# A change to a kernel

A Trainium2 kernel in Tile. Each change is traced through the code before it is run; then its result is given, and at the end why.

## The inputs

From the reference program:

~~~python
D_MODEL = 1024
BATCH = 1
SEQ = 512
DEPTH = 1
HEAD_DIM = 64
NSA_HEADS = 8
NSA_KV_HEADS = 2
SWA_HEADS = 8
SWA_KV_HEADS = 2
N_HEADS = NSA_HEADS + SWA_HEADS
MIX_WIDTH = N_HEADS * HEAD_DIM
CMP_LEN = 32
CMP_STRIDE = 16
CMP_HIDDEN = 128
SEL_LEN = 64
N_SEL = 16
NSA_WINDOW = 512
NSA_Q_BLOCK = 64
SWA_WINDOW = 128
SWA_Q_BLOCK = 128
D_FF = 2816
CONV_W = 3
PLE_DIM = 256
RMS_EPS = 1e-6
NEG_INF = -1e30
FORCE_BONUS = 1e6
NSA_Q_W = NSA_HEADS * HEAD_DIM
NSA_KV_W = NSA_KV_HEADS * HEAD_DIM
NSA_GATE_W = 3 * NSA_HEADS
SWA_Q_W = SWA_HEADS * HEAD_DIM
SWA_KV_W = SWA_KV_HEADS * HEAD_DIM
IN_SPLITS = [NSA_Q_W] + [NSA_KV_W] * 6 + [NSA_GATE_W, SWA_Q_W, SWA_KV_W, SWA_KV_W]
IN_WIDTH = sum(IN_SPLITS)
IN_SPLIT_POINTS = [int(v) for v in np.cumsum(IN_SPLITS)[:-1]]
kernel_name = 'hybrid_nsa_swa_sink_convffn_block'
_drawn_inputs = setup_inputs
def setup_inputs(seed: int = 0) -> dict:
    key = jax.random.key(seed)
    ks = jax.random.split(key, 24)
    f32 = jnp.float32
    L = DEPTH
    def nrm(k, shape, scale):
        return jax.random.normal(k, shape, f32) * scale
    def gain(k):
        return 1.0 + 0.02 * jax.random.normal(k, (L, D_MODEL), f32)
    return {
        'x': nrm(ks[0], (BATCH, SEQ, D_MODEL), 1.0),
        'p': nrm(ks[1], (DEPTH, BATCH, SEQ, PLE_DIM), 1.0),
        'attn_pre_g': gain(ks[2]),
        'w_in': nrm(ks[3], (L, D_MODEL, IN_WIDTH), D_MODEL ** -0.5),
        'cmp_pe_k': nrm(ks[4], (L, CMP_LEN, HEAD_DIM), 0.02),
        'cmp_w1_k': nrm(ks[5], (L, CMP_LEN * HEAD_DIM, CMP_HIDDEN), (CMP_LEN * HEAD_DIM) ** -0.5),
        'cmp_w2_k': nrm(ks[6], (L, CMP_HIDDEN, HEAD_DIM), CMP_HIDDEN ** -0.5),
        'cmp_pe_v': nrm(ks[7], (L, CMP_LEN, HEAD_DIM), 0.02),
        'cmp_w1_v': nrm(ks[8], (L, CMP_LEN * HEAD_DIM, CMP_HIDDEN), (CMP_LEN * HEAD_DIM) ** -0.5),
        'cmp_w2_v': nrm(ks[9], (L, CMP_HIDDEN, HEAD_DIM), CMP_HIDDEN ** -0.5),
        'sinks': nrm(ks[10], (L, SWA_HEADS), 1.0),
        'w_o': nrm(ks[11], (L, MIX_WIDTH, D_MODEL), MIX_WIDTH ** -0.5),
        'attn_post_g': gain(ks[12]),
        'mlp_pre_g': gain(ks[13]),
        'w_gate_up': nrm(ks[14], (L, D_MODEL, 2 * D_FF), D_MODEL ** -0.5),
        'conv_w': nrm(ks[15], (L, CONV_W, D_FF), CONV_W ** -0.5),
        'conv_b': nrm(ks[16], (L, D_FF), 0.01),
        'w_down': nrm(ks[17], (L, D_FF, D_MODEL), D_FF ** -0.5),
        'mlp_post_g': gain(ks[18]),
        'w_ple': nrm(ks[19], (L, PLE_DIM, D_MODEL), PLE_DIM ** -0.5),
        'w_ple_gate': nrm(ks[20], (L, D_MODEL, D_MODEL), D_MODEL ** -0.5),
    }
def setup_inputs(seed=0):
    import zlib
    import numpy as np
    out = dict(_drawn_inputs(seed))
    spreads = {}
    factors = {'cmp_pe_k': 8.0,
     'cmp_pe_v': 6.058,
     'attn_post_g': 3.629,
     'mlp_pre_g': 3.42,
     'conv_b': 23.411,
     'mlp_post_g': 18.652}
    for name, (base, spread) in spreads.items():
        noise = np.random.default_rng([zlib.crc32(name.encode()), seed]).standard_normal(out[name].shape)
        drawn = base * np.exp(spread * noise) if base else spread * noise
        out[name] = __import__('jax').numpy.asarray(drawn.astype(out[name].dtype))
    for name, factor in factors.items():
        out[name] = (out[name] * factor).astype(out[name].dtype)
    return out
~~~

## The kernel

This version passes the check below. Parts that the changes do not touch are left out, as marked.

~~~python
from bisect import insort
from contextlib import contextmanager
import numpy as np
import concourse.bass as bass
import concourse.tile as tile
from concourse import mybir
F32 = mybir.dt.float32
F32R = mybir.dt.float32r
I32 = mybir.dt.int32
AF = mybir.ActivationFunctionType
ALU = mybir.AluOpType
P = 128
T = 512
D = 1024
KC = D // P
NFF = 22
NQT = T // P
HD = 64
NCMP = 32
EPS = 1e-6
BIG = 1e34
SLOPES = [float(np.float32(2.0 ** (-(h + 1) / 2.0))) for h in range(16)]
C_GPRE, C_GPOST, C_GMLP, C_GMPOST = 0, 8, 16, 24
C_CW = 32
C_CB = C_CW + 3 * NFF
C_SINK = C_CB + NFF
C_PEK = C_SINK + 8
C_PEV = C_PEK + 16
NCOL = C_PEV + 16
URGENT = -100000
FILL = 100000
LATE = 200000
SLOTS = {"u": 26, "kn": 4, "p": 6, "pt": 3, "tt": 2, "wh": 6}
BANK = [dict(C="mm", D="mm", U="t", V="t"), dict(C="s", D="o", U="s", V="s"), dict(U="mm", V="mm", C="t", D="t", C1="s", D1="o")]
TTAG = ["p"] * 4 + ["kn", "tt", "pt"] + ["u"] * 5
# ... lines 36 to 43 stand in the diff
HALF = [slice(h * H, (h + 1) * H) for h in range(2)]
TCARGS = dict(schedule_with_timeline_sim=True)
WARM = 9
EARLY = 5
PAIRS = 2
THIRD = (NCMP + 2 * T) // 3
UNITS = 3
SHIFT = {("l", 4): 0.88, ("pe2", 2): -4.0, ("v", 4): 1.95, ("oe", 3): -1.52, ("e", 3): 1.52, ("s", 4): -0.33,
         ("pm", 2): 1.91, ("pn", 2): -0.47, ("g", 4): 1.14, ("oh", 2): 0.97, ("fe", 3): 0.12, ("rc", 3): -1.18,
         ("gc", 2): 1.04, ("m", 4): 0.11, ("n", 4): -2.1}
ORDER = [(k, g, qt) for k in "ns" for g in range(2) for qt in (3, 0, 2, 1)]
PLE_PS = ["mm", "s", "mm", "s", "mm", "s", "o", "s"]
ETAG = ["pt", "u", "u", "u"]
LATE_PS = ["mm", "s", "mm", "s", "s", "mm", "s", "s"]
CYC = ["s", "o", "t", "t", "s", "mm", "s", "mm"]
class Plan:
    LAG = 0.17
    LAGPE = 0.33
    def __init__(self, rooms):
        self.rooms = rooms
        self.ops = {}
        self.users = {}
        self.busy = {p: [] for p in rooms}
    def held(self, room, token):
        self.users[token] = set()
        self.busy[room].append(token)
    def add(self, name, eng, us, rank, f, after=(), take=(), use=(), land=0.0, beside=None):
        assert name not in self.ops, name
        if rank < 100:
            rank += SHIFT.get((name[0], len(name)), 0.0)
        self.ops[name] = (eng, us, rank, f, [a for a in after if a], list(take), land, beside)
        for _, token in take:
# ... lines 76 to 78 left out
    def order(self, free):
# ... lines 80 to 82 left out
        for t, u in self.users.items():
            for n in u:
                uses.setdefault(n, []).append(t)
        for name, op in ops.items():
            after = set(op[4])
            left[name], since[name] = len(after), 0.0
            for a in after:
                assert a in ops, (name, a)
                then.setdefault(a, []).append(name)
        rank = lambda n: ops[n][2]
        for name in sorted(ops, key=rank):
            if not left[name]:
                todo.setdefault(ops[name][0], []).append(name)
        never = 1e9
        def ready(name):
            t, take = since[name], ops[name][5]
            for room in {r for r, _ in take}:
                k = sum(r == room for r, _ in take)
# ... lines 101 to 105 left out
        while len(out) < len(ops):
# ... lines 107 to 128 left out
            out.append((t, name))
# ... lines 130 to 143 left out
    def emit(self, **free):
        for _, name in self.order(free):
            self.ops[name][3]()
class Block:
    def __init__(self, tc, io, ctx):
# ... lines 149 to 155 left out
        self.rp = en(tc.tile_pool(name="rb", bufs=2))
        self.sp = en(tc.tile_pool(name="s", bufs=4))
        self.tp = en(tc.tile_pool(name="tiny", bufs=2))
        self.dp = en(tc.tile_pool(name="away", bufs=1, space=bass.MemoryType.DRAM))
        self.pp = en(tc.tile_pool(name="ps", bufs=1, space=bass.MemoryType.PSUM))
        self.n = 0
        self.ordered = False
# ... lines 163 to 168 left out
        keep = tc.cur_priority
# ... lines 170 to 173 left out
    def nm(self, s):
        self.n += 1
        return f"{self.phase}_{s}_{self.n}"
    def u(self, shape, dtype=F32, tag="u"):
        return self.up.tile(shape, dtype, tag=tag, name=self.nm("u"), bufs=SLOTS[tag])
# ... lines 179 to 186 left out
    def weight(self, src, n=1024, hi_by="act", lo="dve", tag="wh", early=False, keep=False):
# ... lines 188 to 190 left out
        hi, lw = (self.up.tile([P, n], F32R, tag=t, name=self.nm("wh"), bufs=SLOTS[t]) for t in tags)
        if hi_by == "act":
            h = nc.scalar.activation(hi, raw, AF.Copy)
# ... lines 194 to 197 left out
        if keep:
            self.tc.keep_in_program_order(h)
            self.tc.keep_in_program_order(l)
# ... lines 201 to 205 left out
    def mm3(self, ps, wt, off, x, start, stop, keep=False):
# ... lines 207 to 210 left out
        if keep or self.ordered:
            self.tc.keep_in_program_order(r)
# ... lines 213 to 219 left out
    def gemm(self, *a, **k):
        for _ in self.gemm_steps(*a, **k):
# ... lines 222 to 226 left out
    def rstd_col(self, acc, cname, tag="t"):
# ... lines 228 to 230 left out
        for tb in range(n):
            r = nc.tensor.matmul(ps[:, tb : tb + 1], acc[:, tb * P : (tb + 1) * P], self.ones, start=True, stop=True)
            if tb == 0:
                self.tc.keep_in_program_order(r)
        v = self.tiny([P, n], "rv")
        nc.vector.tensor_scalar(v, ps[:, 0:n], 1.0 / D, EPS, op0=ALU.mult, op1=ALU.add)
# ... lines 237 to 239 left out
    def rstd_row(self, y, cname, copy=True, tag="t"):
        nc = self.nc
        pb = self.ps(tag)
        for tb in range(y.shape[1]):
            r = nc.tensor.transpose(pb[:, tb * P : (tb + 1) * P], y[:, tb : tb + 1].broadcast_to([P, P]), self.ident)
            if tb == 0:
                self.tc.keep_in_program_order(r)
# ... lines 247 to 259 left out
    def load_late(self, dst, src):
        self.tc.keep_in_program_order(self.nc.sync.dma_start(dst, src))
# ... lines 262 to 280 left out
    def col(self, i):
        return self.cols[:, i : i + 1]
    def bias_tables(self):
# ... lines 284 to 306 left out
        nc.vector.tensor_scalar(self.nsink, self.cols[:, C_SINK : C_SINK + 8], -1.0, None, op0=ALU.mult)
# ... lines 308 to 311 left out
    def load_x(self):
# ... lines 313 to 317 left out
        keep = self.tc.keep_in_program_order
        raws = []
        for c in range(KC):
# ... lines 321 to 326 left out
            raws.append((xt, wr))
# ... lines 328 to 334 left out
        for c, (xt, wr) in enumerate(raws):
            g = self.u([P, 2, T], F32R)
            hi, lo = (self.u([P, 408], F32R, "wh") for _ in range(2))
            if c == 0:
                squares(0)
                keep(nc.vector.tensor_scalar(g[:, 0, :], xt, self.col(C_GPRE), None, op0=ALU.mult))
                keep(nc.vector.tensor_copy(hi, wr))
            else:
                keep(nc.scalar.activation(g[:, 0, :], xt, AF.Copy, scale=self.col(C_GPRE + c)))
                keep(nc.scalar.activation(hi, wr, AF.Copy))
            keep(nc.vector.tensor_sub(lo, wr, hi.bitcast(F32)))
            keep(nc.vector.scalar_tensor_tensor(g[:, 1, :], xt, self.col(C_GPRE + c), g[:, 0, :].bitcast(F32),
                                                op0=ALU.mult, op1=ALU.subtract))
            self.wv.append((hi, lo))
            self.xg.append(g)
# ... lines 350 to 353 left out
    def v_natural(self):
# ... lines 355 to 358 left out
        for c in range(KC):
            x = self.xg[c]
            hi, lo = self.wv[c]
            for tb in range(NQT):
                ts = slice(tb * P, (tb + 1) * P)
                o = pv[tb][:, :NV]
# ... lines 365 to 370 left out
        for tb in range(NQT):
            v = self.s([P, T])
            nc.scalar.activation(v[:, :NV], pv[tb][:, :NV], AF.Copy, scale=self.r1c[:, tb : tb + 1])
# ... lines 374 to 377 left out
            self.vs.append(vt)
# ... lines 379 to 381 left out
            nc.vector.reciprocal(self.gate[:, tb, :], e)
    def proj_weight(self, f, lo="dve"):
        return self.weight(self.io["win"][f], lo=lo)
    def proj(self, wt, f=None):
# ... lines 386 to 391 left out
        else:
            nc.vector.scalar_tensor_tensor(v, ps, self.qscale[:, f : f + 1], self.r1b, op0=ALU.mult, op1=ALU.mult)
        t = self.u([P, 2, T], F32R, "tt")
        nc.scalar.activation(t[:, 0, :], v, AF.Copy)
# ... lines 396 to 413 left out
    def compress_in(self, w, c_pe):
# ... lines 415 to 434 left out
        nc.scalar.activation(hi, xf, AF.Copy)
        nc.vector.tensor_sub(lo, xf, hi.bitcast(F32))
        return hi, lo
    def compress(self, hi, lo, w1):
# ... lines 439 to 443 left out
        for half in range(2):
            w1t = self.weight(w1[half], early=True)
            for cc in range(4):
                c = half * 4 + cc
                wh, wl = (w[:, cc * 256 : cc * 256 + 256] for w in w1t)
                nc.tensor.matmul(o, hi[:, c, :], wh, start=c == 0, stop=False)
                nc.tensor.matmul(o, hi[:, c, :], wl, start=False, stop=False)
                nc.tensor.matmul(o, lo[:, c, :], wh, start=False, stop=c == KC - 1)
        rs = self.s([P, 256])
        nc.scalar.activation(rs[:NX], o, AF.Copy)
        return rs
    def compress_hidden(self, rs):
# ... lines 456 to 459 left out
        self.tc.keep_in_program_order(nc.tensor.transpose(pt[:, 0:NX], rs[:NX, 0:128], self.ident[:NX, :NX]))
        nc.tensor.transpose(pt[:, 128 : 128 + NX], rs[:NX, 128:256], self.ident[:NX, :NX])
        ab = self.s([P, 2, NX])
        nc.scalar.activation(ab, pt[:, 0:256].rearrange("p (a n) -> p a n", a=2)[:, :, :NX], AF.Copy)
# ... lines 464 to 470 left out
    def first_q(self, f):
        self.phase = "projq"
        self.ordered = True
        for _ in self.proj_q(self.proj_weight(f), f):
            pass
        self.ordered = False
    def compress_out(self, hk, hv):
# ... lines 478 to 487 left out
        self.tc.keep_in_program_order(nc.tensor.matmul(o, w2[:, 0:128], gk, start=True, stop=True))
        for g in range(2):
            nc.tensor.matmul(pk[0:31, 128 + 64 * g : 192 + 64 * g], gv[:, g, :], w2[:, 128:192], start=True, stop=True)
        for g in range(2):
# ... lines 492 to 495 left out
            nc.vector.tensor_scalar(hi, o[:, g, :], 1.0, None, op0=ALU.mult)
# ... lines 497 to 502 left out
        for i in range(1, 4):
            nc.scalar.activation(self.vc[32 * i : 32 * i + 31], self.vc[0:31].bitcast(F32), AF.Copy)
# ... lines 505 to 507 left out
    def scale_rows(self, ap, col, gate=1.0):
        self.tc.keep_in_program_order(self.nc.gpsimd.tensor_scalar(ap, ap, col, gate, op0=ALU.mult, op1=ALU.mult))
    def score(self, o, lhs, kh, kl):
        keep = self.tc.keep_in_program_order
        keep(self.nc.tensor.matmul(o, lhs, kh, start=True, stop=False))
        keep(self.nc.tensor.matmul(o, lhs, kl, start=False, stop=True))
    def soft(self, dst, src, bias, slope, first, out):
        self.tc.keep_in_program_order(self.nc.vector.tensor_tensor_reduce(
            dst, src, bias, op0=ALU.add, op1=ALU.min, scale=slope, scalar=first, accum_out=out))
    def exp(self, p, nm, sm):
        self.tc.keep_in_program_order(self.nc.scalar.activation(p, p, AF.Exp, bias=nm, scale=-1.0, accum_out=sm))
    def plan_units(self, plan, qready):
        nc, a = self.nc, plan.add
        keep = self.tc.keep_in_program_order
# ... lines 522 to 526 left out
        group = [[] for _ in range(4)]
        for i, (kind, g, qt) in enumerate(units):
# ... lines 529 to 678 left out
            for j, (b, kb) in enumerate(blocks):
# ... lines 680 to 696 left out
                def high(j=j, u=u):
                    t = u["t", j] = self.u([P, 2, T], F32R, "pt")
                    keep(nc.scalar.activation(t[:, 0, :], u["pt", j], AF.Copy))
# ... lines 700 to 711 left out
                def high_c(r, j=j, u=u, i=i, place=place):
                    t = self.pair[i % PAIRS]
                    keep(nc.scalar.activation(place(r, False, t), u["pt", j][32 * r : 32 * r + 32, :P], AF.Copy))
# ... lines 715 to 727 left out
                if b < 2:
                    op(("h", i, j), "ACT", 0.475, y, high, [("t", i, j)], [("P", ("P", i, j))], [("pt", i, j)])
# ... lines 730 to 742 left out
            def out_up(u=u):
                u["up"] = self.s([P, T], F32, "as")
                keep(nc.scalar.activation(u["up"][0:64, :], u["po"][64:128, :], AF.Copy))
# ... lines 746 to 751 left out
            def out_high(u=u, k=k, qt=qt):
                if self.mixt[k] is None:
                    self.mixt[k] = [self.u([P, 2, T], F32R) for _ in range(2)]
                keep(nc.scalar.activation(self.mixt[k][0][:, :, qt * P : (qt + 1) * P], u["of"], AF.Copy))
# ... lines 756 to 766 left out
            group[k].append(i)
# ... lines 768 to 771 left out
    def plan_projections(self, plan, order, due, given):
        nc, io, a = self.nc, self.io, plan.add
        keep = self.tc.keep_in_program_order
        ready = {}
        for n, f in enumerate(order):
# ... lines 777 to 781 left out
            def high(z=z):
                z["w"] = [self.u([P, D], F32R, "wh") for _ in range(2)]
                keep(nc.scalar.activation(z["w"][0], z["raw"], AF.Copy))
# ... lines 785 to 791 left out
            def finish(part, f=f, z=z):
                self.phase = "fill"
                if part == 0:
                    z["v"] = self.s([P, T])
                    if f == 8:
                        keep(nc.vector.tensor_mul(z["v"], z["ps"], self.r1b))
                    else:
                        keep(nc.vector.scalar_tensor_tensor(z["v"], z["ps"], self.qscale[:, f : f + 1], self.r1b,
                                                            op0=ALU.mult, op1=ALU.mult))
                elif part == 1:
                    z["t"] = self.u([P, 2, T], F32R, "tt")
                    keep(nc.scalar.activation(z["t"][:, 0, :], z["v"], AF.Copy))
                else:
                    keep(nc.gpsimd.tensor_sub(z["t"][:, 1, :], z["v"], z["t"][:, 0, :].bitcast(F32)))
# ... lines 806 to 818 left out
            if f in given:
                for t in ("wh", "wl"):
                    plan.held("wh", (t, f))
            else:
                a(("w", f), "SP", 1.5, rank - 100, load, (), [("wr", ("raw", f))], land=2.0)
                a(("wh", f), "ACT", 0.95, 0.9 * n - 1.5, high, [("w", f)], [("wh", ("wh", f)), ("wh", ("wl", f))], [("raw", f)])
                a(("wl", f), "POOL", 2.35, 0.9 * n - 1.3, low, [("wh", f)], (), [("raw", f)])
            for c in range(KC):
                last = c == KC - 1
                a(("f", f, c), "PE", 3 * 0.227, rank + c, lambda c=c, step=step: step(c), [("f", f, c - 1) if c else None if f in given else ("wl", f)],
                  [] if c else [("mm", ("mm", f))], [("wh", f), ("wl", f), ("mm", f)] + ([("xg", j) for j in range(KC)] if last else []))
            for part, (eng, us) in enumerate((("DVE", 0.66), ("ACT", 0.52), ("POOL", 1.25))):
                a(("fe", f, part), eng, us, due[f], lambda part=part, finish=finish: finish(part),
                  [("fe", f, part - 1) if part else ("f", f, KC - 1)],
                  [[("s", ("fv", f))], [("tt", ("ft", f))], []][part],
# ... lines 834 to 839 left out
    def plan_out(self, plan, mixed):
        nc, io, a = self.nc, self.io, plan.add
        keep = self.tc.keep_in_program_order
        self.mo = []
        self.x1 = []
# ... lines 845 to 848 left out
        def high(c, half, tag):
            t = z["w", c, half] = [self.u([P, 4 * P], F32R, tag) for _ in range(2)]
            keep(nc.scalar.activation(t[0], z["raw", c, half], AF.Copy))
# ... lines 852 to 864 left out
        def out(c, first):
            if first == 0 and c % 2 == 0:
                self.mo.append(self.u([P, 2, T]))
            m = self.mo[c // 2][:, c % 2, :]
            if first == 0:
                keep(nc.scalar.activation(m, z["ps", c, 0], AF.Copy))
# ... lines 871 to 878 left out
        for c in range(KC):
            for half in range(2):
                rank = 2000 + 1000 * half + 10 * c
                tag = "tt" if half and c == 0 else "wh"
# ... lines 883 to 885 left out
                a(("oh", c, half), "ACT", 0.53, (9.5, 12.2)[half] + 0.5 * c, lambda c=c, half=half, tag=tag: high(c, half, tag),
# ... lines 887 to 910 left out
    def plan_norm(self, plan, z):
        nc, io, a = self.nc, self.io, plan.add
        keep = self.tc.keep_in_program_order
        mm = nc.tensor.matmul
        phase = "r2"
        at = slice
# ... lines 917 to 927 left out
        def high(key, tags):
            z["w", key] = [self.u([P, D], F32R, t) for t in tags]
            keep(nc.scalar.activation(z["w", key][0], z["raw", key], AF.Copy))
# ... lines 931 to 935 left out
        parts += [(f"up{i}", io["gu"][i], "wr", tags, 16.5 + 0.2 * i if i < NB else 23.0 + 2 * (i - NB))
                  for i, tags in enumerate((("wh", "wh"), ("wh", "wh"), ("tt", "tt"), ("u", "u"), ("wh", "wh"), ("p", "p")))]
        for n, (key, src, room, tags, rank) in enumerate(parts):
# ... lines 939 to 941 left out
            op(("hi", key), "ACT", 0.95, rank, lambda key=key, tags=tags: high(key, tags),
# ... lines 943 to 945 left out
        def back(j):
            self.x1.append(self.u([P, 2, T], F32, "p"))
            keep(nc.sync.dma_start(self.x1[j], io["xT"][:, 2 * j : 2 * j + 2, :]))
        for j in range(4):
            op(("x1", j), "SP", 1.6, 3100 + j, lambda j=j: back(j), [end, ("x1", j - 1) if j else None], [("p", ("x1", j))], land=2.2)
            plan.users["x1", j].add("end")
        e = [None] * 4
        def ple(i):
            ps = z["ple", i] = self.ps(PLE_PS[i])
            wh, wl = z["w", f"ple{i // 4}"]
            xh, xl = z["w", "pT"]
            for k in range(2):
                c, x = at((i % 4 * 2 + k) * P, (i % 4 * 2 + k) * P + P), at(k * T, k * T + T)
                r = mm(ps, wh[:, c], xh[:, x], start=k == 0, stop=False)
                keep(r)
                mm(ps, wl[:, c], xh[:, x], start=False, stop=False)
                mm(ps, wh[:, c], xl[:, x], start=False, stop=k == 1)
        def ple_out(i):
            if i % 2 == 0:
                e[i // 2] = self.u([P, 2, T], F32, ETAG[i // 2])
            keep(nc.scalar.activation(e[i // 2][:, i % 2, :], z["ple", i], AF.Copy))
        for i in range(KC):
# ... lines 968 to 972 left out
            if i % 2:
                op(("ea", i // 2), "SP", 0.8, 3200, lambda j=i // 2: self.e.append(self.away(e[j])),
                   [("pe2", i), ("ea", i // 2 - 1) if i > 1 else None], (), [("e", i // 2)], land=3.0)
        def col():
            z["col"] = self.ps("t")
            for tb in range(NQT):
                keep(mm(z["col"][:, tb : tb + 1], z["sq", 0][:, tb * P : tb * P + P], self.ones, start=True, stop=True))
        def mean():
            z["mean"] = self.tiny([P, NQT], "rv")
            keep(nc.vector.tensor_scalar(z["mean"], z["col"][:, 0:NQT], 1.0 / D, EPS, op0=ALU.mult, op1=ALU.add))
# ... lines 983 to 985 left out
        def row():
            z["row"] = self.ps("t")
            for tb in range(NQT):
                keep(nc.tensor.transpose(z["row"][:, tb * P : tb * P + P], z["root"][:, tb : tb + 1].broadcast_to([P, P]), self.ident))
        op(("col",), "PE", 0.9, 3900, col, [("sa", KC - 1)], [("pt", "col")], [("sq", 0)])
        op(("mean",), "DVE", 0.15, 19.0, mean, [("col",)], (), ["col"])
        op(("root",), "POOL", 1.0, 19.0, root, [("mean",)])
        op(("row",), "PE", 0.5, 3900, row, [("root",)], [("pt", "row")])
        def n1(c):
            m = self.mo[c // 2][:, c % 2, :]
            keep(nc.vector.scalar_tensor_tensor(m, m, self.col(C_GPOST + c), z["row"], op0=ALU.mult, op1=ALU.mult))
        def n2(c):
            x = self.x1[c // 2][:, c % 2, :]
            keep(nc.vector.tensor_add(x, x, self.mo[c // 2][:, c % 2, :]))
        def nh(c):
            self.h2.append(self.u([P, 2, T], F32R))
            keep(nc.scalar.activation(self.h2[c][:, 0, :], self.x1[c // 2][:, c % 2, :], AF.Copy, scale=self.col(C_GMLP + c)))
        def nl(c):
            h = self.h2[c]
            keep(nc.vector.scalar_tensor_tensor(h[:, 1, :], self.x1[c // 2][:, c % 2, :], self.col(C_GMLP + c),
                                                h[:, 0, :].bitcast(F32), op0=ALU.mult, op1=ALU.subtract))
        def nq(c):
            keep(nc.scalar.activation(self.mo[c // 2][:, c % 2, :], self.x1[c // 2][:, c % 2, :], AF.Square))
# ... lines 1009 to 1021 left out
        for c in range(KC):
            before = lambda name: (name, c - 1) if c else None
            op(("n1", c), "DVE", 0.66, 20.0 + c, lambda c=c: n1(c), [("row",), before("n1")], (), ["row"])
            op(("n2", c), "DVE", 0.61, 20.1 + c, lambda c=c: n2(c), [("n1", c), ("x1", c // 2)])
# ... lines 1026 to 1037 left out
        def fifth(c):
            if c == 0:
                self.pss.append(self.ps(CYC[0]))
            self.ordered = True
            self.gemm(self.pss[NB], [w[:, c * P : c * P + P] for w in z["w", f"up{NB}"]], [self.h2[c]], c == 0, c == KC - 1)
            self.ordered = False
# ... lines 1044 to 1055 left out
        def col3():
            z["col3"] = self.ps("t")
            for tb in range(NQT):
                keep(mm(z["col3"][:, tb : tb + 1], self.acc3[:, tb * P : tb * P + P], self.ones, start=True, stop=True))
        def mean3():
            z["mean3"] = self.tiny([P, NQT], "rv")
            keep(nc.vector.tensor_scalar(z["mean3"], z["col3"][:, 0:NQT], 1.0 / D, EPS, op0=ALU.mult, op1=ALU.add))
# ... lines 1063 to 1065 left out
        def row3():
            z["row3"] = self.ps("t")
            for tb in range(NQT):
                keep(nc.tensor.transpose(z["row3"][:, tb * P : tb * P + P], z["root3"][:, tb : tb + 1].broadcast_to([P, P]), self.ident))
        def copy3():
            self.r3 = self.rp.tile([P, T], F32, tag="rb", name="r3b")
            keep(nc.vector.tensor_copy(self.r3, z["row3"]))
# ... lines 1073 to 1077 left out
    def attention(self):
        io = self.io
        run = lambda gen: [None for _ in gen]
# ... lines 1081 to 1100 left out
        self.ks = [self.u([P, 2, T], F32R) for _ in range(2)]
        plan = Plan({"p": 6, "P": 3, "ps": 3, "pt": 2, "po": 1, "mm": 2, "wr": 2, "wh": 6, "tt": 2, "s": 4, "as": 2, "un": UNITS, "u": 26, "kn": 4, "pair": PAIRS})
# ... lines 1103 to 1115 left out
        for i, (kind, _, qt) in enumerate(ORDER):
# ... lines 1117 to 1130 left out
    def norm_half(self, h, r, g, mo, x1, hs):
        nc = self.nc
        keep = self.tc.keep_in_program_order
        ts = HALF[h]
        for c in range(KC + 1):
            if c < KC:
                m = mo[c // 2][:, c % 2, ts]
                x = x1[c // 2][:, c % 2, ts]
                if h == 0:
                    hs.append(self.u([P, 2, T], F32R))
                keep(nc.vector.scalar_tensor_tensor(m, m, self.col(g + c), r[:, :H], op0=ALU.mult, op1=ALU.mult))
                keep(nc.vector.tensor_add(x, x, m))
                keep(nc.scalar.activation(hs[c][:, 0, ts], x, AF.Copy))
            if c > 0:
                x = x1[(c - 1) // 2][:, (c - 1) % 2, ts]
# ... lines 1146 to 1148 left out
    def away(self, t):
        d = self.dp.tile(list(t.shape), F32, tag=self.nm("away"), name=self.nm("away"))
        self.nc.sync.dma_start(d, t)
        return d
# ... lines 1153 to 1156 left out
    def conv_gelu(self, j):
# ... lines 1158 to 1160 left out
        w = lambda k: self.col(C_CW + 3 * j + k)
        nc.scalar.activation(c0, a[:, 2 : T + 2], AF.Identity, bias=self.col(C_CB + j), scale=w(2))
        nc.vector.scalar_tensor_tensor(c0, a[:, 1 : T + 1], w(1), c0, op0=ALU.mult, op1=ALU.add)
        nc.vector.scalar_tensor_tensor(c0, a[:, 0:T], w(0), c0, op0=ALU.mult, op1=ALU.add)
        nc.scalar.activation(c0, c0, AF.Gelu_apprx_tanh)
        return c0
    def split_y(self, j, c0):
        nc = self.nc
        y = self.u([P, 2, T], F32R, YTAG[j])
        nc.scalar.activation(y[:, 0, :], c0, AF.Copy)
        nc.vector.tensor_sub(y[:, 1, :], c0, y[:, 0, :].bitcast(F32))
        self.y.append(y)
    def finish_y(self, j, c0, u):
        nc = self.nc
        if j < DIRECT:
            nc.vector.tensor_mul(c0, u, c0)
            self.split_y(j, c0)
            return
        nc.vector.tensor_mul(self.y_room(j), u, c0)
    def y_room(self, j):
        i = (j - DIRECT) % 2
        if i == 0:
            self.yf.append(self.u([P, 2, T], F32))
        return self.yf[-1][:, i, :]
    def mlp_tile(self, j, pa, pu):
        nc = self.nc
        nc.vector.tensor_mul(self.am[j % 2][:, 2:], pa, self.r3)
        c0 = self.conv_gelu(j)
        nc.gpsimd.tensor_mul(c0, c0, self.r3)
        self.finish_y(j, c0, pu)
    def token_sums(self):
        nc = self.nc
# ... lines 1193 to 1219 stand in the diff
        keep = self.tc.keep_in_program_order
        mm = nc.tensor.matmul
        vec, act = nc.vector, nc.scalar
        Q, W = KC // 2, D // 2
        sub, add = vec.tensor_sub, vec.tensor_add
        plan = []
        at = lambda t, f: plan.append((t, len(plan), f))
        start, base = {}, 0.0
        js = range(NPLAIN, NFF)
        for j in js:
            start[j] = base
            base += 10.1 if j in SEVEN else 10.9
        w, st = {}, {}
        def bank():
            self.nps += 1
            return self.ps(CYC[(self.nps - 1) % 8])
        def load(j):
            w[j] = x = {"m": []}
            for i in range(2):
                t = self.u([P, D], F32, "tt") if i else self.wrp.tile([P, D], F32, tag="wr", name=self.nm("wr"))
                keep(nc.sync.dma_start(t, io["gu"][2 * j + i]))
                x["m"].append(t)
        def high(j, k, src, tags):
            hi, lo = (self.u([P, D], F32R, t) for t in tags)
            w[j][k] = (hi, lo, src)
            keep(act.activation(hi, src, AF.Copy))
        def low(j, k):
            hi, lo, src = w[j][k]
            keep(sub(lo, src, hi.bitcast(F32)))
        def sums(j, n):
# ... lines 1250 to 1254 left out
            if n == 1:
                w[j]["s24"] = self.u([P, D], F32, "tt")
                keep(sub(w[j]["s24"][:, :W], s13[:, :W], m0[:, :W]))
            if n == 2:
                keep(sub(w[j]["s24"][:, W:], m0[:, W:], w[j]["s24"][:, :W]))
            if n == 3:
                keep(sub(s13[:, W:], m0[:, :W], m1[:, :W]))
        def last_high(j):
            w[j]["x"] = x = self.u([P, 2, W], F32R, "wh")
            keep(act.activation(x[:, 0, :], w[j]["m"][1][:, W:], AF.Copy))
        def last_low(j):
            x = w[j]["x"]
            keep(sub(x[:, 1, :], w[j]["m"][1][:, W:], x[:, 0, :].bitcast(F32)))
        def product(j, n):
            z = st[j]
            if n in (0, 2, 4):
                z["p"].append(bank()[:, :H])
# ... lines 1272 to 1278 left out
            for p in range(Q):
                x = self.ht[p][b]
# ... lines 1281 to 1285 left out
                mm(ps, hi[:, o], x[:, 1, :], start=False, stop=p == Q - 1, skip_group_check=not fresh)
        def evict(j, n):
            z = st[j]
            a = self.am[j % 2]
            if n == 0:
                z["s"] = self.sp.tile([P, H], F32, tag="s1", name=self.nm("s1"), bufs=2)
                keep(act.activation(z["s"], z["p"][0], AF.Copy))
                z["e"] = self.s([P, 2, H], tag="as")
            if n in (1, 3):
                keep(act.activation(z["e"][:, n // 2, :], z["p"][0], AF.Copy))
            if n == 2:
                keep(add(a[:, 2 : 2 + H], z["s"], z["p"][1]))
            if n == 4:
                keep(add(z["e"][:, 1, :], z["e"][:, 1, :], z["p"][2]))
            if n == 6:
                keep(add(a[:, 2 + H :], z["e"][:, 0, :], z["p"][2]))
        def plain(j, i):
            ps = bank()
            st[j]["p"].append(ps)
            self.ordered = True
            self.gemm(ps, w[j][i][:2], self.hn)
            self.ordered = False
        def conv(j, n):
            a, z = self.am[j % 2], st[j]
            wk = lambda k: self.col(C_CW + 3 * j + k)
            if n == 0:
                z["c"] = self.s([P, T])
                keep(act.activation(z["c"], a[:, 2 : T + 2], AF.Identity, bias=self.col(C_CB + j), scale=wk(2)))
            elif n < 3:
                keep(vec.scalar_tensor_tensor(z["c"], a[:, 2 - n : T + 2 - n], wk(2 - n), z["c"], op0=ALU.mult,
                                              op1=ALU.add))
            else:
                keep(act.activation(z["c"], z["c"], AF.Gelu_apprx_tanh))
        def finish(j):
            z = st[j]
            y = self.y_room(j)
            if j in SEVEN:
                for i, u in enumerate((z["p"][0], z["e"][:, 1, :])):
                    t = slice(i * H, i * H + H)
# ... lines 1325 to 1331 stand in the diff
        at(-4.6, lambda j=j: conv(j, 0))
        at(-4.0, lambda j=j: conv(j, 1))
# ... lines 1334 to 1340 stand in the diff
            at(b - 7.0, lambda j=j: load(j))
            st[j] = {"p": []}
            if j in SEVEN:
                at(b - 1.0, lambda j=j: sums(j, 0))
                at(b - 0.4, lambda j=j: sums(j, 1))
                at(b + 0.2, lambda j=j: sums(j, 2))
                at(b + 0.8, lambda j=j: sums(j, 3))
                at(b + 0.4, lambda j=j: high(j, 0, w[j]["m"][0], ("wh", "wh")))
                at(b + 1.4, lambda j=j: low(j, 0))
                at(b + 1.85, lambda j=j: last_high(j))
                at(b + 2.55, lambda j=j: last_low(j))
                at(b + 2.9, lambda j=j: high(j, 1, w[j]["s24"], ("p", "p")))
                at(b + 3.95, lambda j=j: low(j, 1))
                at(b + 4.7, lambda j=j: high(j, 2, w[j]["s13"], ("p", "pt")))
                at(b + 6.75, lambda j=j: low(j, 2))
                late = G if j - 1 in SEVEN else 0.0
                end = 7 if j + 1 in SEVEN else 6
                for n in range(7):
                    s = t + G * ((0, 1, 2, 3, 4, 5, 0) if late else (0, 2, 1, 4, 3, 6, 0))[n] + (late if n in (1, 2, 3, 4, 5) else 0.0)
                    if n == 0 and j - 1 == SEVEN[0]:
                        s = start[j - 1] + 5 * G
                    if n == 6:
                        s = start.get(j + 1, base) + (G if j + 1 in SEVEN else -0.01)
                    at(s, lambda j=j, n=n: product(j, n))
                    at(s + G * (2.1 if n == 4 and not late else 1) + (-0.02 if n == 0 and late == 0.0 else 0.2), lambda j=j, n=n: evict(j, n))
                at(s + G + 0.95, lambda j=j: conv(j, 0))
                at(s + G + 2.2, lambda j=j: conv(j, 1))
                at(s + G + 2.85, lambda j=j: conv(j, 2))
                at(s + G + 3.5, lambda j=j: conv(j, 3))
# ... lines 1370 to 1376 stand in the diff
                at(t + 6.2, lambda j=j: conv(j, 0))
                at(t + 6.8, lambda j=j: conv(j, 1))
                at(t + 7.45, lambda j=j: conv(j, 2))
                at(t + 8.1, lambda j=j: conv(j, 3))
                at(t + 11.1, lambda j=j: finish(j))
        for t, _, f in sorted(plan, key=lambda x: x[:2]):
            f()
    def mlp_up(self):
        self.phase = "mlpup"
        nc, io = self.nc, self.io
        am = self.u([P, 2, T + 2], F32, "kn")
        self.am = [am[:, i, :] for i in range(2)]
        for a in self.am:
            nc.gpsimd.memset(a[:, 0:2], 0.0)
        self.y = []
        ROT = self.ROT
        pss = self.pss
        raws = []
        for i in range(2):
            raws.append(self.u([P, D], F32))
            self.load_late(raws[i], io["gu"][NB + 2 + i])
        ahead = self.ahead()
        ahead += [self.weight(r, early=True) for r in raws]
        tiles = [(j, i) for j in range(NB // 2, NPLAIN) for i in range(2)]
        self.yf = []
        pp = {}
        sums = self.token_sums()
        for n, (j, i) in enumerate(tiles):
            if n == 0:
                pp[j, i] = pss[NB]
            else:
                wt = ahead.pop(0) if ahead else self.weight(io["gu"][2 * j + i])
                pp[j, i] = self.ps(CYC[n % 8])
                self.ordered = n < 4
                self.gemm(pp[j, i], wt, self.h2)
                self.ordered = False
            if n == 0:
                for k in range(NB // 2):
# ... lines 1415 to 1421 stand in the diff
        self.phase = "mlpup"
        for j in range(DIRECT, NFF):
            self.split_y(j, self.yf[(j - DIRECT) // 2][:, (j - DIRECT) % 2, :])
    def mlp_down(self):
        self.phase = "mlpdown"
        nc, io = self.nc, self.io
        acc = self.s([P, T])
        yo = [self.u([P, 2, T])]
        ks = [range(0, 8), range(8, 16), range(16, NFF)]
        self.pgw = []
        first = []
        for c in range(2):
            ps = self.ps(self.ROT[c])
# ... lines 1435 to 1441 stand in the diff
        run = lambda gen, n: [next(gen, None) for _ in range(n)]
        first = self.norm_half(0, r, C_GMPOST, yo, self.x1, self.x2)
        run(first, 4)
        end(0)
        end(1)
        a1 = acc[:, HALF[1]]
        self.pss = [self.ps(t) for t in ("s", "s", "mm", "mm")]
        run(first, 1)
        self.gate_half(0, range(0, 3))
        y = self.rstd_col(a1, "r4b")
        run(first, 2)
        self.gate_half(0, range(3, 5))
        r = self.rstd_row(y, "r4b", copy=False, tag="o")
        run(first, 2)
        second = self.norm_half(1, r, C_GMPOST, yo, self.x1, self.x2)
        run(second, KC + 1)
        self.gate_half(0, range(5, KC))
        self.gate_half(1, range(KC))
    def down_pairs(self, acc, yo, first):
        nc, io = self.nc, self.io
        keep = self.tc.keep_in_program_order
        mm = nc.tensor.matmul
        vec, act = nc.vector, nc.scalar
        sub, add = vec.tensor_sub, vec.tensor_add
        W = 2 * P
        G, X = 14 * 0.36, 15 * 0.227
        plan = []
        at = lambda t, f: plan.append((t, len(plan), f))
        plain = [self.y[j] for j in PLAIN]
        yt, w, st = {}, {}, [{} for _ in range(3)]
        halves = lambda x: x.rearrange("p (a t) -> p a t", a=2)
        def token(t, n):
            if n == 0:
                b = self.yf[t].rearrange("p a (b t) -> p (a b) t", b=2)
                x = self.u([P, 4, H], F32)
                keep(sub(x[:, 0:2, :], b[:, 1:4:2, :], b[:, 0:2, :]))
                keep(sub(x[:, 2, :], b[:, 3, :], x[:, 0, :]))
                keep(sub(x[:, 3, :], b[:, 2, :], x[:, 2, :]))
# ... lines 1480 to 1484 left out
            keep(act.activation(d[:, 0, :], v, AF.Copy))
            keep(sub(d[:, 1, :], v, d[:, 0, :].bitcast(F32)))
            yt[t].append(d)
            if i == 1:
                tiles = [self.y[DIRECT + 2 * t + i] for i in range(2)] + yt[t][1:]
                yt[t] = [x[:, :, i * H : i * H + H] for x in tiles for i in range(2)]
# ... lines 1491 to 1493 left out
        def high(u, key="raw", n=D, tags=("wh", "wh")):
            z = w[u]
            z[key, 0], z[key, 1] = (self.u([P, n], F32R, t) for t in tags)
            keep(act.activation(z[key, 0], z[key][:, :n], AF.Copy))
# ... lines 1498 to 1500 left out
        def sums(u, n):
# ... lines 1502 to 1508 left out
            if n == 1:
                keep(sub(q[1], q[0], a[0]))
            if n == 2:
                keep(sub(q[2], a[0], a[3]))
            if n == 3:
                keep(sub(q[3], a[1], q[1]))
# ... lines 1515 to 1547 left out
        def blocks(c, n):
            z = {k: x[0] for k, x in st[c]["z"].items()}
            if n == 0:
                st[c]["q"], st[c]["r"] = (self.s([P, T]) for _ in range(2))
                st[c]["s"] = self.sp.tile([P, H], F32, tag="s1", name=self.nm("s1"), bufs=2)
                keep(act.activation(st[c]["q"][:, :H], z["U"][:, :H], AF.Copy))
            q, r, u = st[c]["q"], st[c]["r"], st[c]["s"]
            if n == 1:
                keep(add(u, q[:, :H], z["U"][:, H:]))
                keep(add(q[:, H:], u, z["V"][:, H:]))
            if n == 2:
                keep(add(r[:, :H], u, z["V"][:, :H]))
                keep(add(r[:, H:], r[:, :H], z["V"][:, H:]))
        def join(c, i):
            if i == 0:
                yo.append(self.u([P, 2, T]))
# ... lines 1564 to 1569 left out
        def begun(c):
            m = yo[0][:, c, :]
            keep(act.activation(m, first[c], AF.Copy))
# ... lines 1573 to 1581 left out
        for u in xs(0) + gs(0) + xs(1)[:2] + gs(1) + xs(1)[2:] + gs(2) + xs(2):
            units.append((u, t))
            t += 1.8 if u[:2] == (2, "x") else X if u[1] == "x" else G * (3 / 7, 4 / 7)[u[2]]
        when = dict(units)
        begin = [t for _, t in units]
        for n, (u, t) in enumerate(units):
            b = begin[n - 2] if n > 1 else (-9.6, -4.2)[n]
            early = min(b - 5.5, t - 9.0)
            if u[1] == "x":
# ... lines 1591 to 1595 left out
                tags = ("p", "p") if u == (2, "x", 1, 1) else ("wh", "wh")
                at(b + 0.3, lambda u=u, tags=tags: high(u, "raw", 5 * P, tags))
# ... lines 1598 to 1609 left out
            if part == 0:
                at(early, lambda v=v: load(v, io["dn2"][v[0]][v[1]]))
                at(b + 0.3, lambda v=v: high(v, "raw", 3 * W))
# ... lines 1613 to 1615 left out
            else:
                at(b + 0.3, lambda v=v: high(v, "sum"))
# ... lines 1618 to 1626 left out
        def fetch(n):
            away, i = (self.x1, n) if n < 4 else (self.e, n - 4)
            t = self.u([P, 2, T], F32, ("u", "u", "u", "p", "pt", "p", "p", "p")[n])
            keep(nc.sync.dma_start(t, away[i]))
            away[i] = t
        def gate(n, k):
# ... lines 1633 to 1636 left out
            if k == 1:
                high(u, tags=(("tt", "pt"), ("kn", "pt"), ("tt", "u"), ("u", "u"))[n])
            if k == 2:
                low(u)
                self.pgw.append((w[u]["raw", 0], w[u]["raw", 1]))
# ... lines 1642 to 1655 left out
        def out(h, i, n):
            if len(yo) < 4:
                yo.append(self.u([P, 2, T]))
            m = yo[3][:, i, HALF[h]]
            key = ("o", h, i)
            if n == 0:
                name = "CD"[i] + ("1" if h else "")
                keep(add(m, st[2]["qr"[i]][:, HALF[h]], st[2]["z"][name][0][:, HALF[0]]))
                w[key] = self.s([P, H])
# ... lines 1665 to 1686 left out
        for t, _, f in sorted(plan, key=lambda x: x[:2]):
# ... lines 1688 to 1694 left out
    def ple_gate(self):
# ... lines 1696 to 1698 left out
        for c in range(KC):
# ... lines 1700 to 1704 left out
            for n, (a, b) in enumerate(pieces):
                if c >= NB:
                    ps = self.ps(self.ROT[(c + 1 + n) % 8])
                    self.ordered = c == KC - 1
                    self.gemm(ps[:, a:b], wt, [x[:, :, a:b] for x in self.x2])
                    self.ordered = False
# ... lines 1711 to 1714 left out
                nc.vector.tensor_add(o, s, self.x1[c // 2][:, c % 2, a:b])
# ... lines 1716 to 1727 left out
def tiles(w):
    k, f = w.shape
    return np.ascontiguousarray(w.reshape(k // P, P, f // P, P).transpose(2, 1, 0, 3).reshape(f // P, P, k))
def layout(a):
# ... lines 1732 to 1736 left out
    cols = np.concatenate([
        colmat(a["attn_pre_g"][0]), colmat(a["attn_post_g"][0]), colmat(a["mlp_pre_g"][0]), colmat(a["mlp_post_g"][0]),
        a["conv_w"][0].reshape(3, NFF, P).transpose(2, 1, 0).reshape(P, 3 * NFF), colmat(a["conv_b"][0]),
        np.broadcast_to(a["sinks"][0], (P, 8)), pe(a["cmp_pe_k"][0]), pe(a["cmp_pe_v"][0]),
    ], axis=1)
    win = tiles(np.concatenate([w[:, 0:512], w[:, 1304:1816], w[:, 1816:1944], w[:, 768:896], w[:, 1024:1152],
# ... lines 1743 to 1746 left out
    gu = tiles(a["w_gate_up"][0])
    down = tiles(a["w_down"][0]).reshape(KC, P, NFF, P)
    pairs = down[2:].reshape(3, 2, P, NFF, P)
# ... lines 1750 to 1753 left out
    gu = np.stack([gu[:NFF], gu[NFF:]], axis=1).reshape(2 * NFF, P, D)
    wple = tiles(a["w_ple"][0]).reshape(2, 4, P, 256).transpose(0, 2, 1, 3).reshape(2, P, 1024)
    k2, v2 = a["cmp_w2_k"][0], a["cmp_w2_v"][0]
    r = {
        "xT": chunked(x), "pT": chunked(a["p"][0, 0]), "cols": cols, "win": win, "wv": wv,
        "w1k": w1(a["cmp_w1_k"][0]), "w1v": w1(a["cmp_w1_v"][0]), "w2": np.concatenate([k2, k2, v2], axis=1),
        "wo": tiles(a["w_o"][0]), "gu": gu, "down": down[:2].reshape(2, P, NFF * P), "dn2": dn2, "dnx": dnx,
        "wple": wple, "wpg": tiles(a["w_ple_gate"][0]),
# ... lines 1762 to 1766 left out
    data = layout({k: np.asarray(v) for k, v in inputs.items()})
# ... lines 1768 to 1777 left out
~~~

## The check

Each version is built for the chip and then run in the instruction-level simulator with its race detector on. The run must end, and the outputs must be finite and agree with the reference within bounds. A version can fail by a data race, a semaphore race, a deadlock, NaN or inf, wrong values, a read of memory that it has not written, or a refusal by the build. The simulator fills memory that was never written with NaN and refuses most reads of bytes that still belong to an earlier tile. Tile gives a tile its slot at its first write; tiles of one tag take their slots in the order in which the code first writes them, while other ready work may be reordered; a deadlock over slots is found when the kernel is built.

## Change 1, to the kernel above

~~~diff
--- before.py
+++ after.py
@@ -36,8 +36,9 @@
 PLAIN = [0, 1, 2, *range(15, NFF)]
 YTAG = ["kn"] * 3 + ["tt"] + ["p"] * 2 + ["pt"] * 2 + ["u"] * 14
 LASTCUT = 352
-NPLAIN = 8
-SEVEN = range(9, NFF)
+FORMS = (2.0, 5.0)
+NPLAIN = 5
+SEVEN = range(8, NFF)
 DIRECT = 3
 NB = 4
 H = T // 2
@@ -1193,27 +1194,44 @@
         Q = KC // 2
         self.hn = [None] * KC
         self.ht = []
+        self.tb = []
         flat = lambda x: x.rearrange("p a t -> p (a t)")
         for p in range(Q):
             self.phase = "sums"
             b = self.u([P, 4, H], F32)
+            self.tb.append(b)
             for i in range(2):
                 c = p + Q * i
-                nc.vector.scalar_tensor_tensor(flat(b[:, 2 * i : 2 * i + 2, :]), self.x1[c // 2][:, c % 2, :],
-                                               self.col(C_GMLP + c), self.r3, op0=ALU.mult, op1=ALU.mult)
-            t = self.u([P, 4, H], F32)
-            nc.vector.tensor_sub(t[:, 0:2, :], b[:, 1:4:2, :], b[:, 0:2, :])
-            nc.vector.tensor_sub(t[:, 2, :], b[:, 3, :], t[:, 0, :])
-            nc.vector.tensor_sub(t[:, 3, :], b[:, 2, :], t[:, 2, :])
-            tiles = [self.u([P, 2, T], F32R) for _ in range(4)]
-            for d, x in zip(tiles, (b[:, 0:2, :], b[:, 2:4, :], t[:, 0:2, :], t[:, 2:4, :])):
-                nc.scalar.activation(d[:, 0, :], flat(x), AF.Copy)
-                nc.vector.tensor_sub(d[:, 1, :], flat(x), d[:, 0, :].bitcast(F32))
-            self.hn[p], self.hn[p + Q] = tiles[:2]
-            self.ht.append([x[:, :, i * H : i * H + H] for x in (tiles[0], tiles[1], *tiles[2:]) for i in range(2)])
+                x = flat(b[:, 2 * i : 2 * i + 2, :])
+                nc.vector.scalar_tensor_tensor(x, self.x1[c // 2][:, c % 2, :], self.col(C_GMLP + c), self.r3, op0=ALU.mult, op1=ALU.mult)
+                self.hn[c] = d = self.u([P, 2, T], F32R)
+                nc.scalar.activation(d[:, 0, :], x, AF.Copy)
+                nc.vector.tensor_sub(d[:, 1, :], x, d[:, 0, :].bitcast(F32))
             self.phase = "mlpup"
             yield
-        self.x1 = [self.away(x) for x in self.x1]
+    def token_form(self, p, n):
+        keep = self.tc.keep_in_program_order
+        sub = self.nc.vector.tensor_sub
+        b = self.tb[p]
+        if n == 0:
+            t = self.u([P, 4, H], F32)
+            self.tt = [t, [self.hn[p], self.hn[p + KC // 2]]]
+            keep(sub(t[:, 0:2, :], b[:, 1:4:2, :], b[:, 0:2, :]))
+            return
+        t, tiles = self.tt
+        if n == 1:
+            keep(sub(t[:, 2, :], b[:, 3, :], t[:, 0, :]))
+            keep(sub(t[:, 3, :], b[:, 2, :], t[:, 2, :]))
+            return
+        i = (n - 2) // 2
+        x = t[:, 2 * i : 2 * i + 2, :].rearrange("p a t -> p (a t)")
+        if n % 2 == 0:
+            tiles.append(self.u([P, 2, T], F32R))
+            keep(self.nc.scalar.activation(tiles[-1][:, 0, :], x, AF.Copy))
+        else:
+            keep(sub(tiles[2 + i][:, 1, :], x, tiles[2 + i][:, 0, :].bitcast(F32)))
+        if n == 5:
+            self.ht.append([x[:, :, i * H : i * H + H] for x in tiles for i in range(2)])
     def up_rest(self, pending):
         nc, io = self.nc, self.io
         self.phase = "strassen"
@@ -1325,7 +1343,13 @@
                     keep(vec.tensor_mul(y[:, t], z["c"][:, t], u))
             else:
                 keep(vec.tensor_mul(y, z["p"][1], z["c"]))
+        def away(n):
+            self.x1[n] = self.away(self.x1[n])
         G = 1.44
+        for n in range(4):
+            at(0.5 + 0.8 * n, lambda n=n: away(n))
+            for k in range(6):
+                at(FORMS[0] + FORMS[1] * n + (0.0, 0.6, 0.7, 1.4, 1.35, 2.2)[k], lambda n=n, k=k: self.token_form(n, k))
         j = NPLAIN - 1
         st[j] = {"p": pending}
         at(-5.2, lambda j=j: keep(vec.tensor_mul(self.am[j % 2][:, 2:], pending[0], self.r3)))
@@ -1334,7 +1358,7 @@
         at(-3.35, lambda j=j: conv(j, 2))
         at(-2.7, lambda j=j: conv(j, 3))
         at(-2.0, lambda j=j: nc.gpsimd.tensor_mul(st[j]["c"], st[j]["c"], self.r3))
-        at(0.3, lambda j=j: finish(j))
+        at(1.9, lambda j=j: finish(j))
         for j in js:
             b = start[j] - (10.5 if j == NPLAIN else start[j] - start[j - 1])
             t = start[j]
@@ -1370,7 +1394,7 @@
                 at(s + G + 5.0, lambda j=j: finish(j))
             else:
                 for i in range(2):
-                    at(b + 2.0 + 3 * i, lambda j=j, i=i: high(j, i, w[j]["m"][i], ("wh", "wh") if i else ("p", "p")))
+                    at(b + 2.0 + 3 * i, lambda j=j, i=i: high(j, i, w[j]["m"][i], ("wh", "wh") if i or j == NPLAIN else ("p", "p")))
                     at(b + 3.0 + 3 * i, lambda j=j, i=i: low(j, i))
                     at(t + 5.44 * i, lambda j=j, i=i: plain(j, i))
                 at(t + 5.64, lambda j=j: keep(act.activation(self.am[j % 2][:, 2:], st[j]["p"][0], AF.Copy)))
@@ -1415,7 +1439,7 @@
                     self.mlp_tile(k, pss[2 * k], pss[2 * k + 1])
             if i == 1 and j < NPLAIN - 1:
                 self.mlp_tile(j, pp[j, 0], pp[j, 1])
-            if i == 1 and j >= NPLAIN - 6:
+            if n > 0:
                 next(sums, None)
         self.nps = len(tiles)
         self.up_rest([pp[j, i] for i in range(2)])
@@ -1435,7 +1459,9 @@
             first.append(ps)
             for k in ks:
                 wt = self.weight(io["down"][c][:, k.start * P : k.stop * P], len(k) * P)
+                self.ordered = True
                 self.gemm(ps, wt, [self.y[j] for j in k], k.start == 0, k.stop == NFF)
+                self.ordered = False
         r, end = self.down_pairs(acc, yo, first)
         self.phase = "norm"
         self.x2 = []
~~~

### Trace

1. The diff in order.
   - Constants: `NPLAIN` 8 to 5, `SEVEN` from 9.. to 8.., and new `FORMS`.
   - `token_sums`: each step now makes one `b` and two `hn` tiles (tag "u"). `b` is kept in `self.tb`, and the `away` of x1 is removed.
   - New `token_form`: the t sums and two more "u" tiles per p, all kept in program order, filling `self.ht`.
   - `up_rest`: new `away(n)` and 24 `token_form` entries in the timed plan; `finish` of tile `NPLAIN - 1` moves from 0.3 to 1.9.
   - `high` for j == `NPLAIN`, i = 0 takes "wh" instead of "p".
   - `mlp_up`: `next(sums)` now runs for every n > 0.
   - `mlp_down`: the first gemms are issued with `self.ordered`.

2. Is `hn` complete before its first reader? `tiles` covers j in 2..4, i in 0..1, so n = 0..5. `next(sums, None)` runs at n = 1..5, five times. The generator has Q = 4 yields, so p = 0, 1, 2, 3 finish at n = 1, 2, 3, 4, and the fifth call ends it. Trip p writes `hn[p]` and `hn[p+4]`, so all eight exist before `up_rest`, and plain(5,0) reads them at t = 0. The names are bound in time.

3. Does `token_form` run in a valid order? Offsets for k = 0..5 are 0, 0.6, 0.7, 1.4, 1.35, 2.2, so sorting gives k = 0, 1, 2, 4, 3, 5.
   - k = 0 makes t and writes rows 0 and 1. k = 1 writes rows 2 and 3.
   - k = 2 appends `tiles[2]`, k = 4 appends `tiles[3]`.
   - k = 3 uses `tiles[2 + 0]` and k = 5 uses `tiles[2 + 1]`. Both exist and have their high halves written.
   - k = 5 appends eight views to `ht`, in the same order as the removed code: hn[p], hn[p+4], then t rows 0-1 and 2-3.
   - p = 0 spans 2.0 to 4.2, p = 1 spans 7.0 to 9.2, p = 3 spans 17.0 to 19.2. `self.tt` is never overwritten while in use.
   - First reader of `ht` is product(8, n). Starts are 0, 10.9, 21.8, 32.7 for j = 5, 6, 7, 8, so it comes at 32.7 or later, after 19.2. Every read finds written data.

4. Do the "u" slots (26) overflow? In the loop: `h2` 8, `b` 4, `hn` 8, `yf` 1, raws 2, which is 23. In the forms at p = 3: `hn` 8, one `b`, one t, eight form tiles and two `yf`, which is 20. The Strassen phase ends with `hn` 8, form tiles 8 and `yf` 10 (19 tiles from j = 3, two each), which is 26. The removed code also ended with 16 sum tiles and 10 `yf`. The `tb` and t tiles are last read in `token_form` by 17.6 and are released before the later `yf`. The total fits exactly.

5. Is a "p" slot (6) requested while its holder's last reader comes later? x1 holds 4 and up5 holds 2. Up5's weight is popped from `ahead`, whose builder is not printed; its tag comes from the printed parts list, and its gemm belongs to the tiles loop. high(5,0) at -8.5 uses "wh". high(6,0) takes two "p" at 2.0, with x1[0] and x1[1] stored at 0.5 and 1.3. The x1 stores end at 2.9, high(7,0) is at 12.9 and plain(6,0) at 10.9. high(8,1) takes two at 24.7. Releases come earlier in emission order, so no cycle appears.

6. Does the extra "wh" use (6 slots) cycle? j = 5 takes two pairs at -8.5 and -5.5, read at 0 and 5.44. j = 6 takes one pair at 5.0: six at most, four after plain(5,0). j = 7 takes a pair at 15.9, read at 27.24. j = 8 takes a pair at 22.2 and one tile at 23.65: five. The loop weights are consumed by gemms emitted earlier. It closes.

7. "tt" has 2 slots. m1 of j = 5 is held from -17.5 to -4.5, of j = 6 from -7 to 6.0, of j = 7 from 3.9 to 16.9, of j = 8 from 14.8 to 24.35. s24 of j = 8 is held from 22.2 to 25.75, and load(9) comes at 25.7, when only s24 is held. At most two are live.

8. Does the PSUM rotation shift badly? `self.nps` is 6, so the first `bank()` uses `CYC[6]`, following `CYC[5]` of n = 5. `CYC` holds s three times, o once, t twice, mm twice: eight banks per turn. Plain 5..7 take six and tiles 8..21 take three each, ending at index 54 % 8 = 6. Tag counts match the banks in any phase. pending[1] sits in an "mm" bank until `finish(4)` at 1.9. plain(5,1) at 5.44 takes the other "mm" turn, and index 13 reuses the first one later. Engine against engine on a bank is serialized by the dependency tracking, which the Trainium skill's PSUM page makes necessary, because the hardware raises an error rather than arbitrating. No early reuse remains.

9. `yf` parity: tile 3 appends `yf[0]` in `mlp_tile` (3 < 4), tile 4 is i = 1 and fills its second half at 1.9, and tile 5 appends `yf[1]` at 11.1. `split_y` later reads index (j - 3)//2. Every half that it reads is written.

10. x1 lifetime: the sums read all four x1 tiles before `up_rest`, and each `away(n)` replaces only entry n. `fetch` in `down_pairs` reads the DRAM tile later. The Trainium skill's DMA page says two DMAs are ordered only by a completion wait; here the DRAM tile carries that dependency from store to load. The store is not kept in order.

11. `self.ordered = True` in `mlp_down` fixes PE order to emission order. Those gemms need `y` tiles and weights emitted before them, and the pair products come after. The "u" count there is `yf` 6, `y` 14, `yo` 1 and one token tile, which is 22. The constraint follows code order and closes no cycle.

12. Operands: the subtractions and Copy activations on [P,1024] or [P,512] SBUF data have the same shapes and dtypes as the removed ones. j = 8 joining `SEVEN` gives 14 seven-product tiles instead of 13, through the same formulas, so rounding hardly moves.

13. Forecast: no printed line gives a failure. The riskiest new access is product(8, n) reading `ht` from tiles made in the timed plan. The append at k = 5, at most 19.2 against 32.7, closes it. Residual doubt lies in exact slot counts and unprinted lines. The run is expected to pass.

Verdict before the run: it passes the check (chance of passing: 83 in 100).

### Result

The version passed the check.

## Why change 1 passed

A near version read memory that it had not written, or went out of bounds:

~~~text
RuntimeError: Attempt to read data for sbuf tensor strassen_u_763_3638 (id: 541) accessed memory that's potentially conflicting with
  - nsa_u_471_2267 (line 179, 
~~~

From that version to this one:

~~~diff
--- before.py
+++ after.py
@@ -1230,5 +1230,5 @@
             keep(self.nc.scalar.activation(tiles[-1][:, 0, :], x, AF.Copy))
         else:
-            keep(sub(tiles[-1][:, 1, :], x, tiles[-1][:, 0, :].bitcast(F32)))
+            keep(sub(tiles[2 + i][:, 1, :], x, tiles[2 + i][:, 0, :].bitcast(F32)))
         if n == 5:
             self.ht.append([x[:, :, i * H : i * H + H] for x in tiles for i in range(2)])
~~~

The fragile point is which tile receives each low half. The plan offsets `(0.0, 0.6, 0.7, 1.4, 1.35, 2.2)[k]` sort to k = 0, 1, 2, 4, 3, 5. The append at k = 4 (1.35) therefore comes before the subtraction at k = 3 (1.4). When k = 3 runs, `tiles[-1]` is already `tiles[3]`. The line `keep(sub(tiles[2 + i][:, 1, :], x, tiles[2 + i][:, 0, :].bitcast(F32)))` names its tile by i, so k = 3 fills `tiles[2]` and k = 5 fills `tiles[3]`.

In the near version, `tiles[-1]` sent both subtractions to `tiles[3]`; the second overwrote the first, and `tiles[2][:, 1, :]` was never written. The product line that multiplies by `x[:, 1, :]` reads that half through `self.ht`. The message fits: the read of `strassen_u_763_3638` meets bytes still belonging to `nsa_u_471_2267`, an earlier "u" tile. That this tensor is a `tiles[2]` is likely, since the message names no reading instruction. The deciding rule comes from the code, the sort by time; the refusal comes from the checker's rule on earlier tiles' bytes.

On a chip. No chip run of this version is shown, and a pass in the simulator leaves that open.

The trace in hindsight. The forecast was right. Step 3 decided it: it sorted the offsets and saw that k = 3 uses `tiles[2 + 0]`.

False details:
- Step 4, "last read in `token_form` by 17.6": true for `tb`, but t is read at k = 5, at 19.2.
- Step 7, "s24 of j = 8 is held from 22.2": it is made by `sums(j, 1)` at 21.4. The count of two still holds.
- Step 8, "ending at index 54 % 8 = 6": 48 banks from index 6 end at 53, 53 % 8 = 5.
- Step 12, "on [P,1024] or [P,512]": the new operands have 512 or 256 columns.

Step 5 rested on the unprinted builder of `ahead`. The pass settles the slot and deadlock doubts of steps 4 to 7 and 11 in this check.

To carry over. When straight-line code is split into steps sorted by planned times, sort the offsets by hand and check that any "latest item" index such as `tiles[-1]` still names the intended tile when its step runs.
